# Order in which gathered expert rows take their slots, and the point where lent weight-ring pairs return to weight loads

A Trainium2 kernel in raw Bass, reviewed for correctness before it was run.

## The reference

~~~python
import jax, jax.numpy as jnp
from jax import lax
import numpy as np
import math
D_MODEL = 1024
BATCH = 1
SEQ = 256
DEPTH = 1
HEAD_DIM = 64
SB_HEADS = 8
DIL_GROUPS = ((128, 1), (512, 4), (2048, 16))
DIL_HEADS_PER_GROUP = 4
N_DIL_GROUPS = len(DIL_GROUPS)
DIL_HEADS = DIL_HEADS_PER_GROUP * N_DIL_GROUPS
SB_WIDTH = SB_HEADS * HEAD_DIM
DIL_WIDTH = DIL_HEADS * HEAD_DIM
DIL_OUT_WIDTH = DIL_HEADS_PER_GROUP * HEAD_DIM
IN_COLS = 3 * SB_WIDTH + 3 * DIL_WIDTH + 2 * D_MODEL
Q_BLOCK = 128
ROPE_THETA = 10000.0
PEER_HEADS = 8
PEER_NKEYS = 128
PEER_EXPERTS = PEER_NKEYS * PEER_NKEYS
PEER_QDIM = 256
PEER_HALF = PEER_QDIM // 2
PEER_TOPK = 16
PEER_TOKEN_CHUNK = 128
N_MOD = 6
EPS = 1e-6
def rms_norm(x, g):
    xf = x.astype(jnp.float32)
    y = xf * lax.rsqrt(jnp.mean(xf * xf, axis=-1, keepdims=True) + EPS)
    return (y * g.astype(jnp.float32)).astype(x.dtype)
def modulate(h, shift, scale):
    return h * (1.0 + scale[:, None, :]) + shift[:, None, :]
def rope(x, pos):
    half = HEAD_DIM // 2
    inv = ROPE_THETA ** (-jnp.arange(half, dtype=jnp.float32) / half)
    ang = pos.astype(jnp.float32)[:, None] * inv[None, :]
    cos = jnp.cos(ang)[None, :, None, :]
    sin = jnp.sin(ang)[None, :, None, :]
    xf = x.astype(jnp.float32)
    x1, x2 = xf[..., :half], xf[..., half:]
    return jnp.concatenate([x1 * cos - x2 * sin, x1 * sin + x2 * cos], axis=-1).astype(x.dtype)
def stick_breaking_attention(q, k, v):
    S = q.shape[1]
    scale = HEAD_DIM ** -0.5
    outs = []
    for blk in range(S // Q_BLOCK):
        t0 = blk * Q_BLOCK
        kl = t0 + Q_BLOCK
        qb, kb, vb = q[:, t0:kl], k[:, :kl], v[:, :kl]
        z = jnp.einsum('bqhd,bkhd->bhqk', qb, kb).astype(jnp.float32) * scale
        t_idx = t0 + jnp.arange(Q_BLOCK)
        s_idx = jnp.arange(kl)
        mask = s_idx[None, :] < t_idx[:, None]
        log_1m_beta = jnp.where(mask, jax.nn.log_sigmoid(-z), 0.0)
        after = lax.cumsum(log_1m_beta, axis=3, reverse=True) - log_1m_beta
        a = jnp.where(mask, jnp.exp(jax.nn.log_sigmoid(z) + after), 0.0)
        outs.append(jnp.einsum('bhqk,bkhd->bqhd', a.astype(v.dtype), vb))
    return jnp.concatenate(outs, axis=1)
def dilated_attention(q, k, v):
    B, S = q.shape[:2]
    scale = HEAD_DIM ** -0.5
    n_blocks = S // Q_BLOCK
    def block(blk):
        t = blk * Q_BLOCK + jnp.arange(Q_BLOCK)
        qb = lax.dynamic_slice_in_dim(q, blk * Q_BLOCK, Q_BLOCK, axis=1)
        outs, lses = [], []
        for g, (w, r) in enumerate(DIL_GROUPS):
            n = w // r + 1
            idx = t[:, None] - r * jnp.arange(n)[None, :]
            valid = idx >= 0
            idx_c = jnp.maximum(idx, 0)
            kg = jnp.take(k[:, :, g], idx_c, axis=1)
            vg = jnp.take(v[:, :, g], idx_c, axis=1)
            z = jnp.einsum('bqhd,bqnhd->bhqn', qb[:, :, g], kg).astype(jnp.float32) * scale
            z = jnp.where(valid[None, None], z, -jnp.inf)
            lse = jax.nn.logsumexp(z, axis=-1)
            p = jnp.exp(z - lse[..., None])
            outs.append(jnp.einsum('bhqn,bqnhd->bqhd', p.astype(vg.dtype), vg).astype(jnp.float32))
            lses.append(lse)
        wts = jax.nn.softmax(jnp.stack(lses, axis=0), axis=0)
        wts = jnp.transpose(wts, (0, 1, 3, 2))[..., None]
        return jnp.sum(wts * jnp.stack(outs, axis=0), axis=0).astype(q.dtype)
    out = lax.map(block, jnp.arange(n_blocks))
    return jnp.transpose(out, (1, 0, 2, 3, 4)).reshape(B, S, DIL_HEADS_PER_GROUP, HEAD_DIM)
def peer_ffn(h, w_pq, peer_keys, peer_u, peer_v):
    B, S, D = h.shape
    T = B * S
    ht = h.reshape(T, D)
    q = (ht @ w_pq).reshape(T, PEER_HEADS, 2, PEER_HALF)
    sub = jnp.einsum('thpc,hpnc->thpn', q, peer_keys).astype(jnp.float32)
    s_top, i_top = lax.top_k(sub, PEER_TOPK)
    cand_s = (s_top[:, :, 0, :, None] + s_top[:, :, 1, None, :]).reshape(T, PEER_HEADS, PEER_TOPK * PEER_TOPK)
    cand_i = (i_top[:, :, 0, :, None] * PEER_NKEYS + i_top[:, :, 1, None, :]).reshape(T, PEER_HEADS, PEER_TOPK * PEER_TOPK)
    best_s, pos = lax.top_k(cand_s, PEER_TOPK)
    expert = jnp.take_along_axis(cand_i, pos, axis=-1)
    gate = jax.nn.softmax(best_s, axis=-1)
    hk = PEER_HEADS * PEER_TOPK
    n_chunks = T // PEER_TOKEN_CHUNK
    def chunk(args):
        xc, ec, gc = args
        u = jnp.take(peer_u, ec, axis=0)
        act = jax.nn.gelu(jnp.einsum('cd,ckd->ck', xc, u))
        vv = jnp.take(peer_v, ec, axis=0)
        return jnp.einsum('ck,ckd->cd', gc.astype(xc.dtype) * act, vv)
    out = lax.map(chunk, (ht.reshape(n_chunks, PEER_TOKEN_CHUNK, D),
                          expert.reshape(n_chunks, PEER_TOKEN_CHUNK, hk),
                          gate.reshape(n_chunks, PEER_TOKEN_CHUNK, hk)))
    return out.reshape(B, S, D)
def first_inputs(seed: int = 0) -> dict:
    key = jax.random.key(seed)
    ks = jax.random.split(key, 16)
    D = D_MODEL
    f = jnp.float32
    nrm = lambda k, shape, s: jax.random.normal(k, shape, f) * s
    return {
        "x": nrm(ks[0], (BATCH, SEQ, D), 1.0),
        "c": nrm(ks[1], (BATCH, D), 1.0),
        "w_ada": nrm(ks[2], (DEPTH, D, N_MOD * D), 0.5 * D ** -0.5),
        "b_ada": nrm(ks[3], (DEPTH, N_MOD * D), 0.01),
        "g_mix": 1.0 + nrm(ks[4], (DEPTH, D), 0.02),
        "w_in": nrm(ks[5], (DEPTH, D, IN_COLS), D ** -0.5),
        "w_sb_o": nrm(ks[6], (DEPTH, SB_WIDTH, D), SB_WIDTH ** -0.5),
        "w_dil_o": nrm(ks[7], (DEPTH, DIL_OUT_WIDTH, D), DIL_OUT_WIDTH ** -0.5),
        "w_out": nrm(ks[8], (DEPTH, D, D), D ** -0.5),
        "g_ffn": 1.0 + nrm(ks[9], (DEPTH, D), 0.02),
        "w_pq": nrm(ks[10], (DEPTH, D, PEER_HEADS * PEER_QDIM), D ** -0.5),
        "peer_keys": nrm(ks[11], (DEPTH, PEER_HEADS, 2, PEER_NKEYS, PEER_HALF), PEER_HALF ** -0.5),
        "peer_u": nrm(ks[12], (DEPTH, PEER_EXPERTS, D), D ** -0.5),
        "peer_v": nrm(ks[13], (DEPTH, PEER_EXPERTS, D), PEER_HEADS ** -0.5),
        "g_final": 1.0 + nrm(ks[14], (D,), 0.02),
    }
def first_block(x, c, w_ada, b_ada, g_mix, w_in, w_sb_o, w_dil_o, w_out, g_ffn, w_pq,
              peer_keys, peer_u, peer_v, g_final):
    B, S, D = x.shape
    pos = jnp.arange(S)
    splits = np.cumsum([SB_WIDTH] * 3 + [DIL_WIDTH] * 3 + [D_MODEL]).tolist()
    for layer in range(DEPTH):
        mod = jax.nn.silu(c) @ w_ada[layer] + b_ada[layer]
        sh1, sc1, gt1, sh2, sc2, gt2 = jnp.split(mod, N_MOD, axis=-1)
        h = modulate(rms_norm(x, g_mix[layer]), sh1, sc1)
        proj = h @ w_in[layer]
        q_sb, k_sb, v_sb, q_d, k_d, v_d, gate_sb, gate_d = jnp.split(proj, splits, axis=-1)
        hs = (B, S, SB_HEADS, HEAD_DIM)
        o_sb = stick_breaking_attention(q_sb.reshape(hs), k_sb.reshape(hs), v_sb.reshape(hs))
        hd = (B, S, DIL_HEADS, HEAD_DIM)
        gd = (B, S, N_DIL_GROUPS, DIL_HEADS_PER_GROUP, HEAD_DIM)
        q_dr = rope(q_d.reshape(hd), pos).reshape(gd)
        k_dr = rope(k_d.reshape(hd), pos).reshape(gd)
        o_d = dilated_attention(q_dr, k_dr, v_d.reshape(gd))
        br_sb = o_sb.reshape(B, S, SB_WIDTH) @ w_sb_o[layer]
        br_d = o_d.reshape(B, S, DIL_OUT_WIDTH) @ w_dil_o[layer]
        merged = jax.nn.sigmoid(gate_sb) * br_sb + jax.nn.sigmoid(gate_d) * br_d
        x = x + gt1[:, None, :] * (merged @ w_out[layer])
        h2 = modulate(rms_norm(x, g_ffn[layer]), sh2, sc2)
        x = x + gt2[:, None, :] * peer_ffn(h2, w_pq[layer], peer_keys[layer], peer_u[layer], peer_v[layer])
    return rms_norm(x, g_final)
PLE_DIM = 256
SGU_CHUNK = 128
SGU_GROUPS = 8
SGU_WIDTH = D_MODEL
SGU_GROUP_DIM = SGU_WIDTH // SGU_GROUPS
ATT_HEADS = 16
ATT_WIDTH = ATT_HEADS * HEAD_DIM
MOBA_BLOCK = 256
MOBA_TOPK = 3
Q_CHUNK = 64
REL_BUCKETS = 32
REL_MAX_DIST = 1024
D_FF = 4 * D_MODEL
SPLITS = (SGU_WIDTH, SGU_WIDTH, ATT_WIDTH, ATT_WIDTH, ATT_WIDTH, D_MODEL, D_MODEL)
IN_COLS_2 = sum(SPLITS)
def rms_norm_2(x, g):
    xf = x.astype(jnp.float32)
    y = xf * lax.rsqrt(jnp.mean(xf * xf, axis=-1, keepdims=True) + EPS)
    return (y * g.astype(jnp.float32)).astype(x.dtype)
def layer_norm(x, g, b):
    xf = x.astype(jnp.float32)
    mu = jnp.mean(xf, axis=-1, keepdims=True)
    xc = xf - mu
    y = xc * lax.rsqrt(jnp.mean(xc * xc, axis=-1, keepdims=True) + EPS)
    return (y * g.astype(jnp.float32) + b.astype(jnp.float32)).astype(x.dtype)
def rel_bucket(dist):
    n = jnp.maximum(dist, 0)
    max_exact = REL_BUCKETS // 2
    nf = jnp.maximum(n, max_exact).astype(jnp.float32)
    large = max_exact + (jnp.log(nf / max_exact) / math.log(REL_MAX_DIST / max_exact)
                         * (REL_BUCKETS - max_exact)).astype(jnp.int32)
    large = jnp.minimum(large, REL_BUCKETS - 1)
    return jnp.where(n < max_exact, n, large)
def sgu_mixer(u, v, w_s, b_s, ln_g, ln_b):
    B, S, _ = u.shape
    nc = S // SGU_CHUNK
    v = layer_norm(v, ln_g, ln_b)
    vg = v.reshape(B, nc, SGU_CHUNK, SGU_GROUPS, SGU_GROUP_DIM)
    causal = jnp.tril(jnp.ones((SGU_CHUNK, SGU_CHUNK), dtype=bool))
    w = jnp.where(causal, w_s, 0).astype(v.dtype)
    mixed = jnp.einsum('gts,bnsgc->bntgc', w, vg) + b_s.T[None, None, :, :, None].astype(v.dtype)
    return u * mixed.reshape(B, S, SGU_WIDTH)
_gather_blocks = jax.vmap(jax.vmap(lambda blocks, idx: blocks[idx]))
def moba_attention(q, k, v, rel_bias):
    B, H, S, dh = q.shape
    nb = S // MOBA_BLOCK
    topk = min(MOBA_TOPK, nb)
    kb = k.reshape(B, H, nb, MOBA_BLOCK, dh)
    vb = v.reshape(B, H, nb, MOBA_BLOCK, dh)
    k_mean = jnp.mean(kb.astype(jnp.float32), axis=3).astype(k.dtype)
    scale = dh ** -0.5
    table = rel_bias.T
    h_idx = jnp.arange(H)[None, :, None, None, None]
    pos_in_block = jnp.arange(MOBA_BLOCK)
    n_chunks = S // Q_CHUNK
    q_chunks = q.reshape(B, H, n_chunks, Q_CHUNK, dh).transpose(2, 0, 1, 3, 4)
    n_sel = topk * MOBA_BLOCK
    def one_chunk(args):
        c, q_c = args
        q_pos = c * Q_CHUNK + jnp.arange(Q_CHUNK)
        own = (c * Q_CHUNK) // MOBA_BLOCK
        gate = jnp.einsum('bhqd,bhnd->bhqn', q_c, k_mean).astype(jnp.float32)
        gate = jnp.where(jnp.arange(nb) < own, gate, -jnp.inf)
        _, sel = lax.top_k(gate, topk)
        sel_valid = sel < own
        k_sel = _gather_blocks(kb, sel)
        v_sel = _gather_blocks(vb, sel)
        s_sel = jnp.einsum('bhqd,bhqkmd->bhqkm', q_c, k_sel).astype(jnp.float32) * scale
        k_pos_sel = sel[..., None] * MOBA_BLOCK + pos_in_block
        dist_sel = q_pos[:, None, None] - k_pos_sel
        s_sel = s_sel + table[h_idx, rel_bucket(dist_sel)].astype(jnp.float32)
        s_sel = jnp.where(sel_valid[..., None], s_sel, -jnp.inf)
        k_own = lax.dynamic_index_in_dim(kb, own, axis=2, keepdims=False)
        v_own = lax.dynamic_index_in_dim(vb, own, axis=2, keepdims=False)
        s_own = jnp.einsum('bhqd,bhmd->bhqm', q_c, k_own).astype(jnp.float32) * scale
        dist_own = q_pos[:, None] - (own * MOBA_BLOCK + pos_in_block)[None, :]
        s_own = s_own + table[:, rel_bucket(dist_own)].astype(jnp.float32)
        s_own = jnp.where(dist_own >= 0, s_own, -jnp.inf)
        s_all = jnp.concatenate([s_sel.reshape(B, H, Q_CHUNK, n_sel), s_own], axis=-1)
        probs = jax.nn.softmax(s_all, axis=-1).astype(v.dtype)
        p_sel = probs[..., :n_sel].reshape(B, H, Q_CHUNK, topk, MOBA_BLOCK)
        p_own = probs[..., n_sel:]
        return (jnp.einsum('bhqkm,bhqkmd->bhqd', p_sel, v_sel)
                + jnp.einsum('bhqm,bhmd->bhqd', p_own, v_own))
    out = lax.map(one_chunk, (jnp.arange(n_chunks), q_chunks))
    return out.transpose(1, 2, 0, 3, 4).reshape(B, H, S, dh)
def second_inputs(seed: int = 0) -> dict:
    key = jax.random.key(seed)
    ks = jax.random.split(key, 20)
    f32 = jnp.float32
    nrm = lambda k, shape, s: jax.random.normal(k, shape, f32) * s
    L = DEPTH
    return {
        "x": nrm(ks[0], (BATCH, SEQ, D_MODEL), 1.0),
        "p": nrm(ks[1], (DEPTH, BATCH, SEQ, PLE_DIM), 1.0),
        "norm_mix_g": 1.0 + nrm(ks[2], (L, D_MODEL), 0.05),
        "w_in": nrm(ks[3], (L, D_MODEL, IN_COLS_2), D_MODEL ** -0.5),
        "w_sgu_spatial": nrm(ks[4], (L, SGU_GROUPS, SGU_CHUNK, SGU_CHUNK), SGU_CHUNK ** -0.5),
        "b_sgu_spatial": 1.0 + nrm(ks[5], (L, SGU_GROUPS, SGU_CHUNK), 0.1),
        "ln_v_g": 1.0 + nrm(ks[6], (L, SGU_WIDTH), 0.05),
        "ln_v_b": nrm(ks[7], (L, SGU_WIDTH), 0.02),
        "rel_bias": nrm(ks[8], (REL_BUCKETS, ATT_HEADS), 0.5),
        "w_out": nrm(ks[9], (L, D_MODEL, D_MODEL), D_MODEL ** -0.5),
        "norm_ffn_g": 1.0 + nrm(ks[10], (L, D_MODEL), 0.05),
        "w_ff1": nrm(ks[11], (L, D_MODEL, D_FF), D_MODEL ** -0.5),
        "w_ff2": nrm(ks[12], (L, D_FF, D_MODEL), D_FF ** -0.5),
        "norm_ple_g": 1.0 + nrm(ks[13], (L, D_MODEL), 0.05),
        "w_ple_gate": nrm(ks[14], (L, D_MODEL, D_MODEL), D_MODEL ** -0.5),
        "w_ple_proj": nrm(ks[15], (L, PLE_DIM, D_MODEL), PLE_DIM ** -0.5),
        "norm_final_g": 1.0 + nrm(ks[16], (D_MODEL,), 0.05),
    }
def second_block(x, p, norm_mix_g, w_in, w_sgu_spatial, b_sgu_spatial, ln_v_g, ln_v_b, rel_bias,
              w_out, norm_ffn_g, w_ff1, w_ff2, norm_ple_g, w_ple_gate, w_ple_proj, norm_final_g):
    B, S, _ = x.shape
    offsets = np.cumsum(SPLITS)[:-1].tolist()
    for i in range(DEPTH):
        h = rms_norm_2(x, norm_mix_g[i])
        proj = h @ w_in[i]
        za_u, za_v, q, k, v_att, g_a, g_b = jnp.split(proj, offsets, axis=-1)
        y_a = sgu_mixer(jax.nn.gelu(za_u), jax.nn.gelu(za_v), w_sgu_spatial[i], b_sgu_spatial[i],
                        ln_v_g[i], ln_v_b[i])
        heads = lambda t: t.reshape(B, S, ATT_HEADS, HEAD_DIM).transpose(0, 2, 1, 3)
        y_b = moba_attention(heads(q), heads(k), heads(v_att), rel_bias)
        y_b = y_b.transpose(0, 2, 1, 3).reshape(B, S, ATT_WIDTH)
        merged = jax.nn.sigmoid(g_a) * y_a + jax.nn.sigmoid(g_b) * y_b
        x = x + merged @ w_out[i]
        h = rms_norm_2(x, norm_ffn_g[i])
        x = x + jnp.square(jax.nn.relu(h @ w_ff1[i])) @ w_ff2[i]
        gate = jax.nn.sigmoid(rms_norm_2(x, norm_ple_g[i]) @ w_ple_gate[i])
        x = x + gate * (p[i] @ w_ple_proj[i])
    return rms_norm_2(x, norm_final_g)
def setup_inputs(seed=0):
    out = dict(first_inputs(seed))
    for name, value in second_inputs(seed + 1).items():
        if name != "x":
            out[name + "_2"] = value
    return out
def reference(
    x, c, w_ada, b_ada, g_mix, w_in, w_sb_o, w_dil_o, w_out, g_ffn, w_pq, peer_keys, peer_u,
    peer_v, g_final, p_2, norm_mix_g_2, w_in_2, w_sgu_spatial_2, b_sgu_spatial_2, ln_v_g_2,
    ln_v_b_2, rel_bias_2, w_out_2, norm_ffn_g_2, w_ff1_2, w_ff2_2, norm_ple_g_2, w_ple_gate_2,
    w_ple_proj_2, norm_final_g_2,
):
    x = first_block(
        x, c, w_ada, b_ada, g_mix, w_in, w_sb_o, w_dil_o, w_out, g_ffn, w_pq, peer_keys, peer_u,
        peer_v, g_final,
    )
    return second_block(
        x, p_2, norm_mix_g_2, w_in_2, w_sgu_spatial_2, b_sgu_spatial_2, ln_v_g_2, ln_v_b_2,
        rel_bias_2, w_out_2, norm_ffn_g_2, w_ff1_2, w_ff2_2, norm_ple_g_2, w_ple_gate_2,
        w_ple_proj_2, norm_final_g_2,
    )
_drawn_inputs = setup_inputs
def setup_inputs(seed=0):
    import zlib
    import numpy as np
    out = dict(_drawn_inputs(seed))
    spreads = {}
    factors = {'b_ada': 5.446,
     'g_mix': 8.0,
     'g_ffn': 6.124,
     'ln_v_g_2': 4.943,
     'ln_v_b_2': 8.0,
     'norm_ple_g_2': 26.278}
    for name, (base, spread) in spreads.items():
        noise = np.random.default_rng([zlib.crc32(name.encode()), seed]).standard_normal(out[name].shape)
        drawn = base * np.exp(spread * noise) if base else spread * noise
        out[name] = __import__('jax').numpy.asarray(drawn.astype(out[name].dtype))
    for name, factor in factors.items():
        out[name] = (out[name] * factor).astype(out[name].dtype)
    return out
~~~

## The kernel before

This version deadlocked:

~~~text
DeadlockException: Deadlock detected!
simulate(): machine quiescent with 26 timeline(s) still parked — deadlock:
  core 0 I-11376: parked on SemWait { wait: SyncWait { sync_type: semaphore, id: 107, ant_name: Some("done_OT"), wait_mode: sem_ge_imm, wait_value: Some(46), wait_reg: None }, receive_overhead_ns: 7 }
  core 0 I-11378: parked on DeviceAcquire { device: Engine { engine: DVE, component: WAIT_STAGE }, role: OTHER, parts: DeviceParts { mask: 65535, mode: 0 } }
  core 0 I-11634: parked on SemWait { wait: SyncWait { sync_type: semaphore, id: 96, ant_name: Some("barrier_Pool_Activation_PE_DVE_SP_gather"), wait_mode: sem_ge_imm, wait_value: Some(4), wait_reg: None }, receive_overhead_ns: 8 }
  core 0 I-11657: parked on DeviceAcquire { device: Engine { engine: Activation, component: WAIT_STAGE }, role: OTHER, parts: DeviceParts { mask: 65535, mode: 0 } }
  core 0 I-4057: parked on DeviceAcquire { device: Engine { engine: PE, component: WAIT_STAGE }, role: OTHER, parts: DeviceParts { mask: 65535, mode: 0 } }
  core 0 I-4057: parked on SemWait { wait: SyncWait { sync_type: semaphore, id: 118, ant_name: Some("tile_in2"), wait_mode: sem_ge_imm, wait_value: Some(112), wait_reg: None }, receive_overhead_ns: 29 }
  core 0 I-4058: parked on DeviceAcquire { device: Engine { engine: PE, component: WAIT_STAGE }, role: OTHER, parts: DeviceParts { mask: 65535, mode: 0 } }
[cut]
~~~

Parts that the change does not touch are left out, as marked.

~~~python
from contextlib import ExitStack
import numpy as np
import concourse.bass as bass
from concourse import mybir
F32 = mybir.dt.float32
U32 = mybir.dt.uint32
ALU = mybir.AluOpType
ACT = mybir.ActivationFunctionType
AX = mybir.AxisListType
P = 128
T, D = 256, 1024
TT, KC = T // P, D // P
HD = 64
SBW, DILW = 512, 768
SB_PAIRS = SBW // P
DIL_G, DIL_HP = 3, 2
DIL_RATE = (1, 4, 16)
DIL_WIN = (128, 512, 2048)
NH, NK, TOPK = 8, 128, 16
NU = TT * NH
DFF = 4096
AH = 16
NBUCK = 32
PLE = 256
EPS = 1e-6
SCALE = HD ** -0.5
GELU_A, GELU_C = 0.044715, float(np.sqrt(2.0 / np.pi))
NEG = -1e30
LOWEST = -3.0e38
RING = 12
OWN, LENT, VR = 3, 2, 6
ROW_SLOTS = OWN + LENT + VR // 2
EARLY = 63
LAG = 2
ARENA = 28272
SECOND_END = 18254
BANKS = ("M0", "M1", "SA", "S0", "S1", "T0", "T1", "OT")
VECTORS = ("g_mix", "g_ffn", "g_final", "norm_mix_g_2", "norm_ffn_g_2", "norm_ple_g_2", "norm_final_g_2")
STICKS = [(s, j) for lo in (0, 2) for s in ("sq", "sk") for j in (lo, lo + 1)]
FIRST = list(STICKS)
FIRST += [("sv", j) for j in range(SB_PAIRS)]
FIRST += [(s, x) for x in range(6) for s in ("dq", "dk")]
FIRST += [("dv", j) for j in range(6)]
FIRST += [(s, c) for c in range(KC) for s in ("ga", "gb")]
FIRST += [("br0", c) for c in range(KC)]
FIRST += [("out0", c) for c in range(KC)]
GUESTS = [("ldv", j) for j in range(4)] + [("q1", half) for half in (0, 1)]
FIRST += [("q0", half) for half in (0, 1)] + GUESTS
FIRST += [("lsv", j) for j in range(SB_PAIRS)]
FIRST += [("lga", 0), ("lgb", 0)]
GROUPS = [("v0", 4), ("v1", 4), ("bq0", 4), ("bk0", 4), ("bq1", 4), ("bk1", 4), ("va0", 4), ("va1", 4), ("u0", 4), ("u1", 4),
          ("ga0", 4), ("ga1", 4), ("gb0", 4), ("gb1", 4), ("plp", 2), ("wo0", 4), ("wo1", 4)]
GROUPS += [(f"ff1{g}", 4) for g in range(8)] + [("ff20", 16), ("ff21", 16), ("ple0", 4), ("ple1", 4)]
WINDOW = {name: w for w, (name, _) in enumerate(GROUPS)}
QUARTERS = sum(n for _, n in GROUPS)
LEAD = 8
def head_of(u):
    return u if u < NH else NU - 1 - u
SPREAD = 8
TURN_AT, turn_here = [], 0
for n in range(LEAD + QUARTERS):
    if turn_here > NH * TOPK or n % 16 == 15 and n // 16 < SPREAD:
        TURN_AT.append(None)
    else:
        TURN_AT.append(turn_here)
        turn_here += 1
def due(n):
    return [n - LAG] if LAG <= n < NU * TOPK else list(range(n - LAG, n)) if n == NU * TOPK else []
OPENERS, CYCLES = (4, 6, 0, 1, 3, 2, 7), ((4, 6, 0, 1, 3, 2, 7, 5), (6, 0, 1, 2, 7, 5))
ROW_SLOT, landings = [], {s: [] for s in range(ROW_SLOTS)}
for n in range(NU * TOPK):
    s = (OPENERS + 7 * CYCLES[0])[n] if n < EARLY else CYCLES[1][(n - EARLY) % len(CYCLES[1])]
    ROW_SLOT.append((s, len(landings[s]) + 1, landings[s][-1] if landings[s] else None))
    landings[s].append(n)
HALF = P // 2
def late_gates(phase):
    return [(("lga", "lgb")[n % 2], n // 2) for n in range(4 * (phase + 1), 4 * (phase + 2))]
SHARED = len(FIRST)
for phase in range(-1, NH - 1):
    u = phase + 3
    if phase in (3, 4):
        what = "br1" if phase == 3 else "out1"
        FIRST += [(what, c) for c in range(4)] + [(f"q{u}", 0), (f"q{u}", 1)] + [(what, c) for c in range(4, KC)]
    elif phase < 3:
        FIRST += late_gates(phase)[2 if phase < 0 else 0:2] + [(f"q{u}", 0), (f"q{u}", 1)] + late_gates(phase)[2:]
    else:
        FIRST += [(f"q{u}", 0), (f"q{u}", 1)]
TURNS = 0
for n in range(0, LEAD + QUARTERS, 2):
    turns_here = [t for t in TURN_AT[n:n + 2] if t is not None]
    for t in turns_here:
        if t // TOPK + NH + 2 < NU and t % TOPK == 5:
            FIRST += [(f"q{t // TOPK + NH + 2}", half) for half in (0, 1)]
    if n >= LEAD:
        FIRST += [("w0", n - LEAD), ("w0", n - LEAD + 1)]
    TURNS += len(turns_here)
assert TURNS == NH * TOPK + 1
ALONE = len(FIRST)
PLP = range(sum(n for _, n in GROUPS[:WINDOW["plp"]]), sum(n for _, n in GROUPS[:WINDOW["plp"] + 1]))
FIRST += [("w1", n) for n in range(QUARTERS) if n not in PLP]
LATE = ALONE - 12
PAIRS = RING // 2
KEPT = {("q8", half): ("q7", half) for half in (0, 1)}
SLOT, BEFORE = {}, {}
loads, held = [0] * (PAIRS + len(GUESTS) // 2), [None] * PAIRS
order = list(range(PAIRS))
for n in range(0, len(FIRST), 2):
    pair = FIRST[n:n + 2]
    if n == SHARED:
        order = [4, 5, 3]
    elif n == LATE:
        order = sorted(range(VR // 2), key=lambda s: landings[OWN + LENT + s][-1]) + order
    if pair[0] in KEPT:
        p = SLOT[KEPT[pair[0]]][0] // 2
        order.append(p)
    elif pair[0] in GUESTS:
        p = PAIRS + GUESTS.index(pair[0]) // 2
        loads[p] += 1
    else:
        if pair[0] == ("lga", 0):
            order = [0]
        p = order.pop(0)
        if pair[0] not in KEPT.values():
            order.append(p)
        loads[p] += 1
        BEFORE[pair[0]] = held[p]
        held[p] = pair[1]
    for i, name in enumerate(pair):
        SLOT[name] = (2 * p + i, 16 * loads[p])
(X3_SQ, X3_ROOT, R3, X4_SQ, X4_ROOT, R4, R4H, LN_PART, _, LN_SUM, LN_NEG, LN_SQ, LN_ROOT, LN_INV, X5_SQ, _, X5_SUM, R5,
 X6_SQ, _, X6_SUM, X6_ROOT, R6, R6H, X7_SQ, _, _, X7_SUM, X7_ROOT, R7) = range(30)
LAST = ((("ple0", 0, 512), ("ple1", 512, 1024)), (("ple0", 0, 512), ("ple1", 512, 768), ("ple1b", 768, 1024)))
class Steps:
    def __init__(self, sem):
        self.sem, self.n, self.reg, self.per, self.at = sem, 0, None, 0, 0
    def tick(self):
        self.n += 1
        return self.sem
    def now(self):
        return self.n if self.reg is None else self.reg * self.per + self.n
    def enter(self, reg, per):
        self.reg, self.per, self.at = reg, per, self.n
    def leave(self, bodies):
        assert self.n - self.at == self.per, (self.n - self.at, self.per)
        self.n, self.reg = self.at + bodies * self.per, None
def build(nc, A, K, out):
    with ExitStack() as ctx:
        def sb(name, shape, dt=F32):
            return ctx.enter_context(nc.sbuf_tensor(name, shape, dt))
        def sem(name):
            return ctx.enter_context(nc.semaphore(name))
        idents = sb("ident", [P, 4 * HALF])
        ident, swap, twice = idents[:, 0:P], idents[:, HALF:HALF + P], idents[:, P + HALF:P + 2 * HALF]
        ones = sb("ones", [P, P])
        eps_cols = sb("eps", [P, 2])
        eps, eps4 = eps_cols[:, 0:1], eps_cols[:, 1:2]
        xT = sb("xT", [P, KC, T])
        hT = sb("hT", [P, KC, T])
        tmp = sb("tmp", [P, KC, T])
        merged = sb("merged", [P, KC, T])
        roots = sb("roots", [P, 2, T])
        rt, rstd = roots[:, 0, :], roots[:, 1, :]
        warm = sb("warm", [P, 8])
        ring = sb("ring", [P, RING, KC, P])
        NVEC = len(VECTORS) * KC
        vecT = sb("vecT", [P, NVEC + 6 * KC])
        col = {n: vecT[:, KC * i:KC * (i + 1)] for i, n in enumerate(VECTORS)}
        b_ada_col = vecT[:, NVEC:NVEC + 6 * KC]
        half_gain = sb("half_gain", [P, KC])
        modT = sb("modT", [P, 6 * KC])
        mod = [modT[:, KC * i:KC * (i + 1)] for i in range(6)]
        first_mod, first_base = (ap[:, 0:2 * KC].rearrange("p (s c) -> p s c", s=2) for ap in (modT, b_ada_col))
        gain2 = sb("gain2", [P, KC])
        half_gt1 = sb("half_gt1", [P, KC])
        first_root = sb("first_root", [P, 3])
        keysT = sb("keysT", [P, 2 * NH, NK])
        iota = sb("iota", [P, TOPK])[:, :]
        arena = sb("arena", [P, ARENA])
        carved = [0]
        def carve(*shape, dt=F32):
            n = int(np.prod(shape))
            ap = arena[:, carved[0]:carved[0] + n]
            carved[0] += n
            assert carved[0] <= ARENA, carved[0]
            if dt is not F32:
                ap = ap.bitcast(dt)
            if len(shape) == 2:
                ap = ap.rearrange("p (a b) -> p a b", b=shape[1])
            elif len(shape) == 3:
                ap = ap.rearrange("p (a b c) -> p a b c", b=shape[1], c=shape[2])
            return ap
        at_gate = carved[0]
        gate = carve(TT * KC, 2, P)
        qs, ks = carve(SB_PAIRS, T), carve(SB_PAIRS, T)
        vs = carve(TT, SBW)
        at_dil = carved[0]
        roped = carve(DIL_G * DIL_HP, 2, T)
        vd = carve(TT, DILW)
        osb, odl = carve(SB_PAIRS, T), carve(DIL_HP, T)
        mark = carved[0]
        zm, ez, sp = carve(2, 512), carve(2, 512), carve(2, 512)
        carved[0] = mark
        sd, pt = carve(2, 768), carve(2, 768)
        stick_neg = carve(P)
        dil_neg = carve(DIL_G * 384)
        tri = carve(P)
        cosT, sinT = merged[:, 0, :], merged[:, 1, :]
        branch = pt[:, :, 0:2 * P]
        carved[0] = SECOND_END
        raw = tmp[:, 0:4, :].rearrange("p (a s) t -> p a s t", s=2)
        rope_a, rope_b = tmp[:, 4:6, :], tmp[:, 6:8, :]
        swapped = merged[:, 4:8, :].rearrange("p (a s) t -> p a s t", s=2)
        at_rows = carved[0]
        own_rows = carve(OWN, 2 * D)
        gained = arena[:, carved[0]:carved[0] + KC * (P + 1)].rearrange("p (c t) -> p c t", t=P + 1)
        h_rows0 = carve(D)
        dg = carve(16, HALF)
        mark = carved[0]
        silu_row = carve(D)
        carved[0] = mark
        qT = carve(4, P)
        s16 = carve(2, TOPK)
        i16 = carve(2, TOPK, dt=U32)
        i16f = carve(2, TOPK)
        cand, cand_w = carve(TOPK, TOPK), carve(TOPK * TOPK)
        carved[0] -= TOPK * TOPK
        hot = carve(2 * TOPK, TOPK)
        pos = carve(TOPK, dt=U32)
        pos_ab = carve(2, TOPK, dt=U32)
        pos_f = carve(2, TOPK)
        pick = carve(2, TOPK)
        expert_f = carve(TOPK)
        expert = carve(3, TOPK, dt=U32)
        best = carve(2, TOPK)
        gate_w, gate_n = carve(2, TOPK), carve(2, 1)
        gate_s, gate_r = carve(2, 1), carve(2, 1)
        act_x, act_a, act_b, act_t = carve(2, TOPK), carve(2, TOPK), carve(2, TOPK), carve(2, TOPK)
        act_g = carve(2, TOPK)
        wgt = carve(2, TOPK)
        dil_neg_max, dil_sum, dil_rcp = carve(2), carve(2), carve(2)
        sub = arena[:, at_gate:at_gate + 3 * 2 * NK].rearrange("p (a b n) -> p a b n", a=3, b=2)
        squares = tmp[:, 0:4, :].rearrange("p a t -> p (a t)").rearrange("p (c t) -> p c t", t=P)
        tile_merged = merged[:, 0:4, :].rearrange("p a t -> p (a t)").rearrange("p (c t) -> p c t", t=P)
        h_rows = [h_rows0, merged[:, 4:8, :].rearrange("p a t -> p (a t)")]
        guests = own_rows.rearrange("p s (h c n) -> p (s h) c n", h=2, n=P)
        row_slots = [own_rows[:, n, :] for n in range(OWN)]
        row_slots += [b[:, :, :].rearrange("p c t -> p (c t)") for b in (tmp, merged)]
        row_slots += [ring[:, n:n + 2, :, :].rearrange("p s c n -> p (s c n)") for n in range(0, VR, 2)]
        ada_slots = [arena[:, lo:lo + KC * 512].rearrange("p (b k) -> p b k", k=D)
                     for lo in (at_rows, at_rows + KC * 512, at_gate, at_dil)]
        c_tanh = hT[:, 0:4, :].rearrange("p c t -> p (c t)")
        shift_cols = cand.rearrange("p a b -> p (a b)").rearrange("p (h t) -> p h t", t=P)
        at_attention, at_second = at_rows, at_gate + 3 * 2 * NK
        carved[0] = at_second
        x_tok = carve(TT, D)
        gt2_row = carve(D)
        rel0 = carve(AH, P)
        vec_a, vec_b = carve(D), carve(D)
        h_a, h_b = carve(KC, P), carve(KC, P)
        sgu_v, sgu_u = carve(D), carve(D)
        v_att = carve(TT, D)
        at_ff = carved[0]
        s0, p0 = carve(2, 512), carve(2, 512)
        q2T = carve(KC, P)
        qk_tok = carve(2, 512)
        carved[0] = at_ff
        ffT = carve(DFF // P, P)
        bsT = carve(KC)
        col2 = carve(30)
        soft_neg, soft_sum, soft_inv = carve(2, 4), carve(AH), carve(AH)
        assert carved[0] <= at_attention, carved[0]
        carved[0] = at_attention
        rel1 = carve(AH, T)
        s1, p1 = carve(2, 1024), carve(2, 1024)
        y_b = qk_tok.rearrange("p a n -> p (a n)")
        ple = sgu_v, tmp[:, 4:8, :].rearrange("p a t -> p (a t)")
        o_tok = sgu_u
        k2T = xT
        z2 = merged[:, 0:2, :].rearrange("p a t -> p (a t)")
        sq2 = merged[:, 2:4, :].rearrange("p a t -> p (a t)")
        sguT = tmp[:, 0:4, :].rearrange("p a t -> p (a t)").rearrange("p (c t) -> p c t", t=P)
        pT = roots
        gt2_diag = sgu_u.rearrange("p (c t) -> p c t", t=P)
        products = sgu_v, v_att[:, 1, :]
        sgu_mask = z2[:, 0:P]
        ps = {b: None for b in BANKS}
        for b in ("M0", "M1", "SA"):
            ps[b] = ctx.enter_context(nc.psum_tensor(f"ps_{b}", [P, 512], F32))[:, :]
        wide = ctx.enter_context(nc.psum_tensor("ps_S", [P, 1024], F32))
        ps["S0"], ps["S1"] = wide[:, 0:512], wide[:, 512:1024]
        twin = ctx.enter_context(nc.psum_tensor("ps_T", [P, 1024], F32))
        ps["T0"], ps["T1"] = twin[:, 0:512], twin[:, 512:1024]
        ps["OT"] = ctx.enter_context(nc.psum_tensor("ps_OT", [P, 512], F32))[:, :]
        done = {b: sem(f"done_{b}") for b in BANKS}
        free = {b: sem(f"free_{b}") for b in BANKS}
        claims = {b: 0 for b in BANKS}
        use = {}
        quarter_done = {}
        tile_in = [sem(f"tile_in{s}") for s in range(PAIRS + len(GUESTS) // 2)]
        vec_in, ident_in, x_in, key_in, const_in, const2_in = (
            sem(n) for n in ("vec_in", "ident_in", "x_in", "key_in", "const_in", "const2_in"))
# ... lines 302 to 367 left out
        def _(pe):
# ... lines 369 to 802 left out
            def second_scores(t, a):
                W = (t + 1) * P
# ... lines 805 to 960 left out
        def _(eng):
# ... lines 962 to 1032 left out
            eng.dma_start(vec_b, A["ln_v_g_2"].partition_broadcast(P)).then_inc(vec_b_in, 16)
            first_tiles(FIRST.index(("q9", 0)), ALONE + 4)
            eng.wait_ge(v_used, NU * TOPK)
            eng.dma_start(rel1.rearrange("p a b -> p (a b)"), A["rel1"]).then_inc(rel1_in, 16)
            first_tiles(ALONE + 4, len(FIRST))
            eng.wait_ge(o_ready, 2)
            eng.dma_start(out[0, tile_tok(1), 512:1024], o_tok[:, 512:1024]).then_inc(out_done, 16)
# ... lines 1040 to 1076 left out
        def _(act):
            st = Steps(act_step)
            F = nc.scalar.activation
# ... lines 1080 to 1369 left out
            def second_exp(t, a):
                W = (t + 1) * P
# ... lines 1372 to 1568 left out
        def _(dve):
            st = Steps(dve_step)
            V = nc.vector
# ... lines 1572 to 2016 left out
            def second_soft(t, a):
                W = (t + 1) * P
# ... lines 2019 to 2221 left out
def shape_constants():
# ... lines 2223 to 2227 left out
    K = {"ident": np.eye(P, dtype=f)[:, np.r_[0:P, 0:HALF, 0:HALF]], "tri": (p[:, None] >= p[None, :]).astype(f),
# ... lines 2229 to 2293 left out
def kernel(**inputs):
# ... lines 2295 to 2299 left out
    for name, value in laid.items():
        arrays[f"in_{name}"] = np.ascontiguousarray(value)
        A[name] = nc.dram_tensor(f"in_{name}", arrays[f"in_{name}"].shape, F32, kind="ExternalInput").ap()
    constants = shape_constants()
    constants["vecT"] = vec
    for name, value in constants.items():
        arrays[f"const_{name}"] = np.ascontiguousarray(value)
        K[name] = nc.dram_tensor(f"const_{name}", value.shape, F32, kind="ExternalInput").ap()
    out = nc.dram_tensor("out", (1, T, D), F32, kind="ExternalOutput").ap()
# ... lines 2309 to 2312 left out
~~~

## The change

Expert rows of the PEER layer are gathered into eight slots, three of which are pairs of the weight ring, still lent out while tile 1's rows run beside tile 0's second block. The edit reorders the six-slot cycle used from row 63 on, so that the lent pairs (slots 6, 7, 5) receive their last rows before own slots 2 and 0. It also moves `LATE`, the load from which these pairs carry weight quarters again, from twelve to eight entries before `ALONE`. The weight stream should then take the pairs back without holding up the quarters that run beside the last row turns.

~~~diff
--- before.py
+++ after.py
@@ -65,9 +65,9 @@
         TURN_AT.append(turn_here)
         turn_here += 1
 def due(n):
     return [n - LAG] if LAG <= n < NU * TOPK else list(range(n - LAG, n)) if n == NU * TOPK else []
-OPENERS, CYCLES = (4, 6, 0, 1, 3, 2, 7), ((4, 6, 0, 1, 3, 2, 7, 5), (6, 0, 1, 2, 7, 5))
+OPENERS, CYCLES = (4, 6, 0, 1, 3, 2, 7), ((4, 6, 0, 1, 3, 2, 7, 5), (0, 1, 6, 7, 5, 2))
 ROW_SLOT, landings = [], {s: [] for s in range(ROW_SLOTS)}
 for n in range(NU * TOPK):
     s = (OPENERS + 7 * CYCLES[0])[n] if n < EARLY else CYCLES[1][(n - EARLY) % len(CYCLES[1])]
     ROW_SLOT.append((s, len(landings[s]) + 1, landings[s][-1] if landings[s] else None))
@@ -97,9 +97,9 @@
 assert TURNS == NH * TOPK + 1
 ALONE = len(FIRST)
 PLP = range(sum(n for _, n in GROUPS[:WINDOW["plp"]]), sum(n for _, n in GROUPS[:WINDOW["plp"] + 1]))
 FIRST += [("w1", n) for n in range(QUARTERS) if n not in PLP]
-LATE = ALONE - 12
+LATE = ALONE - 8
 PAIRS = RING // 2
 KEPT = {("q8", half): ("q7", half) for half in (0, 1)}
 SLOT, BEFORE = {}, {}
 loads, held = [0] * (PAIRS + len(GUESTS) // 2), [None] * PAIRS
~~~

## The check

The check is the build for the chip, then a run in the instruction-level simulator with its race detector on. The run must end, and the outputs must be finite and agree with the reference within bounds. The ways it can end:

A. it passes
B. a data race: two accesses to the same memory (SBUF, PSUM or DRAM) that nothing orders, a PSUM bank conflict among them
C. a semaphore race: a wait that different increments can meet, or an increment or clear that is not ordered with a wait and can change what the wait sees
D. deadlock or hang: instructions wait on each other for ever, whether the build finds the cycle, the simulator stops, or the run times out
E. NaN or inf turns up in an output or on the way
F. wrong values: finite, but they differ from the reference by more than the check allows
G. a read of memory that was never written or still holds another tile's data, or an access out of bounds
H. the build refuses the kernel: no space, an operand or instruction that the hardware rules do not allow, or a check of the builder such as low-precision accumulation
I. the chip stops the program with an error

## The review, before the run

**What stopped the earlier version.** PE was parked on `tile_in2 >= 112`, the seventh load of pair 2. Replaying the `SLOT` loop gives pair 2 six loads before `SHARED`: sticks, dq/dk, dv, ga/gb, br0 and lsv. The seventh is therefore the first entry at the old `LATE`, quarters w0 126 and 127.

The old cycle ended with slot 7 = row 253, slot 5 = 254 and slot 6 = 255, so that load had to follow the use of row 253. `due` uses row 253 at turn 127, which `TURN_AT` puts at n = 135. Quarter 126 belongs to n = 134. PE needed the quarter before the turn that frees its buffer, which fits the parked wait.

**The new end of the row stream.** Rows 63 to 255 are 193 rows, and 192 % 6 = 0.
- Row 255 takes slot 0 and row 254 takes slot 2.
- Row 253 takes slot 5, 252 slot 7 and 251 slot 6.
- Sorting by last landing puts pairs 1, 2, 0 in front of the rotating `[4, 5, 3]`.

| pair | last row | turn, n of use | next quarters | n of quarters |
|---|---|---|---|---|
| 1 | 251 | 125, 133 | 130, 131 | 138, 139 |
| 2 | 252 | 126, 134 | 132, 133 | 140, 141 |
| 0 | 253 | 127, 135 | 134, 135 | 142, 143 |

The last turn, 128, is at n = 136. Each late quarter comes after the turn that frees its pair, whether a step runs its quarters before or after its turns. There is still room if the quarters run one two-step group earlier. Quarters 126 to 129 now use pairs 3 and 4 and depend only on earlier quarters.

**Queue order.** `first_tiles(..., ALONE + 4)` precedes `eng.wait_ge(v_used, NU * TOPK)`. After `LATE` the pairs run 1, 2, 0, a, b, c, so the loads up to `ALONE + 4` include all of w0 and w1 0 to 3. The last two of those pairs wait for w0 127 and 129. Nothing that turn 128 needs sits behind the `v_used` wait, so that cycle is closed.

**Transition at row 63.** Previous holders of rows 63 to 68 become 57, 58, 56, 61, 62, 60. The shortest reuse distance is five, for rows 66 and 67. Row 66 waits for row 61, whose v is used at turn 63, three turns before row 66 is needed. This costs lookahead but makes no cycle. From row 69 on the distance is six.

These holders are no longer monotone. That is harmless if each gather waits for its own third field of `ROW_SLOT`. Gather code that waits only once for several rows would be exposed; it is not shown.

**Checked and safe.**
- `LATE` keeps its parity, so `n == LATE` is still met by the step of two.
- Slots 3 and 4 (`tmp`, `merged`) keep their last rows 59 and 55, so their return is unchanged.
- Openers, guests, `KEPT` and the first lending of pairs 0 to 2 are unchanged.
- Own slots 0 and 2 now hold rows 255 and 254. `rel1` overlays slots 0 and 1 and is loaded after `v_used` reaches 256. `s1` overlays slot 2 and belongs to tile 1's attention, which follows turn 128 in PE order.
- Landing counts and `16 * loads[p]` are rebuilt from the same tables, so producers and consumers stay matched.
- No shape, dtype, operand or arithmetic changes.

**Least trusted place.** This is the hidden wait in `first_tiles` that guards a lent pair at its first late load. If it follows `landings`, it waits for rows 251, 252 and 253. Even a fixed wait for all 256 rows would be met at n = 136, before quarter 130. A second doubt is tile 1's second block, which the stopped run never reached.

A 0.74, B 0.06, C 0.02, D 0.10, E 0.01, F 0.04, G 0.02, H 0.01, I 0.00

Forecast: A

## The result

The version passed the check. It also gave the right result on a Trainium2 chip.

## Why

**The earlier run decides which place mattered.** It stopped with PE parked on `tile_in2` at `wait_value: Some(112)`, which is 16 times 7. Replaying the `SLOT` loop gives pair 2 six loads before `SHARED`: sticks, dq/dk, dv, ga/gb, br0 and lsv. After `SHARED` the order is `[4, 5, 3]`, so its seventh load is the first one at `LATE`.

`QUARTERS` is 138, so `ALONE - 12` names w0 quarters 126 and 127. In the table of steps quarter 126 belongs to n = 134. With the old cycle, slot 7, which is pair 2, held row 253. `due(255)` gives row 253 to turn 127, counted from tile 1's first row, and `TURN_AT` puts that turn at n = 135.

In step order the waiter, n = 134, stands before the use that frees the pair, n = 135. If the load waits for that use, PE waits for a load that waits for work placed later. The wait inside `first_tiles` is not printed, so this last link is inferred from the parked value and the tables.

**After the change the order is the right way round.** The cycle `(0, 1, 6, 7, 5, 2)` gives row 251 to pair 1, row 252 to pair 2 and row 253 to pair 0. They are used at n = 133, 134 and 135. `LATE = ALONE - 8` starts their late loads at quarter 130, so the pairs carry quarters 130 to 135, which belong to n = 138 to 143. Every holder stands at least five steps before its waiter. Rows 254 and 255 now sit in own slots 2 and 0 and hold no weight pair.

**Queue order.** `first_tiles(ALONE + 4, len(FIRST))` stands behind `eng.wait_ge(v_used, NU * TOPK)`. All w0 loads and w1 0 to 3 stand ahead of it. The last turn, at n = 136, therefore needs no load that is issued after that wait.

**Own slots.** `rel1` covers own slots 0 and 1, and its load follows the same `v_used` wait. This still orders it after row 255, which now lies in slot 0. `s1` covers slot 2, now the slot of row 254. What orders its first write is not printed; the race detector raised nothing.

**The seam at row 63.** The previous holders of rows 63 to 68 are rows 57, 58, 56, 61, 62 and 60. They no longer rise. Each row carries its own holder as the third field of `ROW_SLOT`. The pass shows that the gathers are ordered well enough, though their code is not printed.

**Small slips.**
- With an odd `LATE`, `n == LATE` would never be met by `range(0, len(FIRST), 2)`, and the lent pairs would never return to the weights. Not run.
- With the new cycle and `ALONE - 12`, quarter 126 (n = 134) would follow row 251 (n = 133) by one step. That might or might not hold. Not run.
- With the old cycle and `ALONE - 8`, quarters 130, 132 and 134 (n = 138, 140, 142) would follow rows 253, 254 and 255 (n = 135, 136, 136). By these tables that also looks ordered. Not run.

**Not settled.** No run separates the two edits, so the evidence does not show that both were needed. The order of quarters and turns inside one step is not printed either.

## On a chip

The simulator's pass comes from one run with one timing of row gathers and weight loads, while on a chip only a DMA's full completion count says that its bytes have landed, as the Trainium skill's page "DMA: Bandwidth & Descriptors" states. The version also gave the right result on a Trainium2 chip; nothing shown says how many runs that covers.

## The review in hindsight

The review was right. The deciding step was the table that sets the last row of each lent pair against the quarters that reuse it, closed by "Each late quarter comes after the turn that frees its pair, whether a step runs its quarters before or after its turns." Tying the parked value 112 to the seventh load of pair 2 made sure that the table looked at the pair that had failed.

Two flaws are real but small. The review judged the two edits only together, although the same table, reworked with the old cycle's rows, suggests that the later `LATE` alone already puts the quarters after their rows. It also counts turns on two scales: "turn 127" counts from the start of tile 1's rows, while "turn 63" is the argument of `due`, counted from row 0. Neither changes the forecast.

## What to carry to other kernels

When a buffer is lent from one stream to another, write down for each lent slot the step of its last use and the step of its first need after the return, and check that the reload waits for the last use and that no chain of waits makes that use depend on work placed at or after the first need; where one engine does both, the use has to stand earlier in its code. Where a semaphore counts one slot's loads alone and is not cleared, the parked wait value divided by the increment per load names the exact load, which shows which slot to work out first. When an edit changes both the slot order and the return point, work out each half alone too, since a pass of the two together does not show which one mattered.
